# A change to a kernel

A Trainium2 kernel in Tile for eight cores. Each change is traced through the code before it is run; then its result is given, and at the end why.

## The inputs

From the reference program:

~~~python
D_MODEL = 2048
BATCH = 1
SEQ = 512
DEPTH = 1
MEM_LEN = 256
DA_HEADS = 4
DA_HEAD_DIM = 128
DA_V_DIM = 2 * DA_HEAD_DIM
RET_HEADS = 4
RET_QK_DIM = 128
RET_V_DIM = 256
MIX_WIDTH = DA_HEADS * DA_V_DIM + RET_HEADS * RET_V_DIM
COL_SIZES = (
    DA_HEADS * 2 * DA_HEAD_DIM,
    DA_HEADS * 2 * DA_HEAD_DIM,
    DA_HEADS * DA_V_DIM,
    RET_HEADS * RET_QK_DIM,
    RET_HEADS * RET_QK_DIM,
    RET_HEADS * RET_V_DIM,
    RET_HEADS * RET_V_DIM,
)
IN_COLS = sum(COL_SIZES)
XATTN_HEADS = 4
XATTN_HEAD_DIM = D_MODEL // XATTN_HEADS
D_FF = ((8 * D_MODEL + 3 * 256 - 1) // (3 * 256)) * 256
BLOCK = 128
CHUNK = 128
NORM_EPS = 1e-6
NEG_INF = -1e30
kernel_name = "hybrid_diffattn_retention_block"
_drawn_inputs = setup_float32
def setup_float32(seed: int = 0) -> dict:
    key = jax.random.key(0)
    ks = jax.random.split(key, 24)
    f32 = jnp.float32
    def w(k, shape, fan_in):
        return jax.random.normal(k, shape, f32) * fan_in ** -0.5
    def gain(k, shape):
        return 1.0 + 0.02 * jax.random.normal(k, shape, f32)
    return {
        "x": jax.random.normal(ks[0], (BATCH, SEQ, D_MODEL), f32),
        "mem": jax.random.normal(ks[1], (BATCH, MEM_LEN, D_MODEL), f32),
        "norm_mix_g": gain(ks[2], (DEPTH, D_MODEL)),
        "w_in": w(ks[3], (DEPTH, D_MODEL, IN_COLS), D_MODEL),
        "lambda_q1": 0.1 * jax.random.normal(ks[4], (DEPTH, DA_HEAD_DIM), f32),
        "lambda_k1": 0.1 * jax.random.normal(ks[5], (DEPTH, DA_HEAD_DIM), f32),
        "lambda_q2": 0.1 * jax.random.normal(ks[6], (DEPTH, DA_HEAD_DIM), f32),
        "lambda_k2": 0.1 * jax.random.normal(ks[7], (DEPTH, DA_HEAD_DIM), f32),
        "da_subln_g": gain(ks[8], (DEPTH, DA_V_DIM)),
        "w_o": w(ks[9], (DEPTH, MIX_WIDTH, D_MODEL), MIX_WIDTH),
        "norm_x_g": gain(ks[10], (DEPTH, D_MODEL)),
        "norm_mem_g": gain(ks[11], (DEPTH, D_MODEL)),
        "w_xq": w(ks[12], (DEPTH, D_MODEL, D_MODEL), D_MODEL),
        "w_xk": w(ks[13], (DEPTH, D_MODEL, D_MODEL), D_MODEL),
        "w_xv": w(ks[14], (DEPTH, D_MODEL, D_MODEL), D_MODEL),
        "w_xo": w(ks[15], (DEPTH, D_MODEL, D_MODEL), D_MODEL),
        "norm_ffn_g": gain(ks[16], (DEPTH, D_MODEL)),
        "w_gate": w(ks[17], (DEPTH, D_MODEL, D_FF), D_MODEL),
        "w_up": w(ks[18], (DEPTH, D_MODEL, D_FF), D_MODEL),
        "w_down": w(ks[19], (DEPTH, D_FF, D_MODEL), D_FF),
        "norm_f_g": gain(ks[20], (D_MODEL,)),
    }
def setup_float32(seed=0):
    import zlib
    import numpy as np
    out = dict(_drawn_inputs(seed))
    spreads = {}
    factors = {'lambda_q1': 6.996,
     'da_subln_g': 5.815,
     'norm_x_g': 8.0,
     'norm_mem_g': 8.0,
     'norm_ffn_g': 4.615,
     'norm_f_g': 2.872}
    for name, (base, spread) in spreads.items():
        noise = np.random.default_rng([zlib.crc32(name.encode()), seed]).standard_normal(out[name].shape)
        drawn = base * np.exp(spread * noise) if base else spread * noise
        out[name] = __import__('jax').numpy.asarray(drawn.astype(out[name].dtype))
    for name, factor in factors.items():
        out[name] = (out[name] * factor).astype(out[name].dtype)
    return out
def setup_inputs():
    return {k: jnp.asarray(v).astype(jnp.bfloat16) for k, v in setup_float32(0).items()}
~~~

## The kernel

This version passes the check below. Parts that the changes do not touch are left out, as marked.

~~~python
import math
import numpy as np
from concourse import mybir
import concourse.bass as bass
BF = mybir.dt.bfloat16
# ... lines 6 to 11 stand in the diff
G8 = [list(range(8))]
C8 = ("core_a", "core_b", "hbm")
EPS = 1e-6
LAM_INIT = 0.8 - 0.6 * math.exp(-0.3 * 0)
def input_shard_spec():
    return {
        "w_o": (None, None, C8),
        "norm_x_g": (None, C8),
        "w_xq": (None, None, ("core_a", "core_b")),
        "w_xk": (None, None, ("core_a", "core_b")),
        "w_xv": (None, None, C8),
        "w_xo": (None, None, C8),
# ... lines 24 to 52 left out
def kernel(tc, ins, outs):
    nc = tc.nc
    V, S, P, T, Q = nc.vector, nc.scalar, nc.gpsimd, nc.tensor, nc.sync
    tab_d = nc.inline_tensor(_tables().reshape(1024, 648), name="own_tab")
    x2d = ins["x"][0]
    mem2d = ins["mem"][0]
    pid = Q.partition_id()
    pid_a = S.partition_id()
    pid_p = P.partition_id()
# ... lines 62 to 67 left out
    with tc.sbuf_pool(name="sb", bufs=1) as sp, tc.sbuf_pool(name="wk", bufs=2) as wp, \
            tc.psum_pool(name="ps", bufs=4) as pp, tc.psum_pool(name="pf", bufs=2) as pf, \
            tc.psum_pool(name="pt", bufs=2) as pq, \
# ... lines 71 to 77 left out
        class Block:
            def __init__(self, dsts, sems, stream=None, skip=0):
                self.cm = tc.collective(replica_groups=G8, shared_outs=dsts, sems=sems, stream=stream)
                self.cc = self.cm.__enter__()
                self.left = list(self.cc.sems)[skip:]
            def send(self, srcs, dsts, pats):
                r = self.left.pop(0)
                tot = 0
                for s, d, pat in zip(srcs, dsts, pats):
                    tot += self.cc.remote_dma_broadcast_einops(d, s, remote_sem=r, repeat=pat)
                self.cc.wait_inc(r, tot, acquire=list(dsts))
                if not self.left:
                    self.cm.__exit__(None, None, None)
        def collective(srcs, dsts, pats, stream=None):
            Block(list(dsts), 1, stream).send(srcs, dsts, pats)
        xT = sp.tile([128, 16, 512], BF, name="xT", tag="C")
        xg = sp.tile([128, 16, 512], HF, name="xg", tag="U")
        W = sp.tile([128, 16, 768], BF, name="W", tag="A")
        xoT = sp.tile([128, 2, 512], BF, name="xoT")
        gm = sp.tile([128, 2, 16], BF, name="gm")
        wv = ins["w_in"][0].rearrange("(k p) c -> p k c", p=128)
        def load_w(engs, a, b):
            for i, (o, d, w) in enumerate(((0, 0, 256), (1, 256, 128), (2, 384, 128), (3, 512, 256))):
                eng, p = engs[i % len(engs)]
                r, h = p // 4, p % 4
                o = (h * 256 + r * 5120, 1024 + h * 256 + r * (2560 - h * 128),
                     1152 + h * 256 + r * (1920 - h * 128), 2048 + h * 256 + r * 2048)[o]
                eng.dma_start(out=W[:, a:b, d:d + w], in_=wv[:, a:b, bass.ds(o, w)])
        def load_x(a, b):
            Q.dma_start_transpose(out=xT[:, a:b, :], in_=x2d[:, a * 128:b * 128])
# ... lines 108 to 112 left out
        idc = sp.tile([128, 136], F32, name="idc")
        idf, cst = idc[:, 0:128], idc[:, 128:136]
        SQ, PQ, QQ = (S, pid_a), (P, pid_p), (Q, pid)
        load_x(0, 1)
        load_w([SQ, PQ], 0, 1)
        Q.dma_start_transpose(out=gm[:, 0:1, :], in_=ins["norm_mix_g"][0].rearrange("(k p) -> k p", p=128))
        load_x(1, 2)
        load_w([SQ, PQ], 1, 2)
# ... lines 121 to 128 stand in the diff
        smalls = [(lamr[:, i, :], ins[nm][0:1, :]) for i, nm in
                  enumerate(("lambda_q1", "lambda_k1", "lambda_q2", "lambda_k2"))]
        smalls += [(gsub[:], ins["da_subln_g"][0].rearrange("(t p) -> p t", p=128)),
# ... lines 132 to 144 stand in the diff
        wkv = ins["w_xk"][0].rearrange("(k p) c -> p k c", p=128)
        for a in (0, 4, 8, 12):
            Q.dma_start(out=wk[:, a:a + 4], in_=wkv[:, a:a + 4])
# ... lines 148 to 154 stand in the diff
            if len(paced) >= depth:
                tc.add_manual_dep(d.ins, paced[-depth].ins.name, mybir.DependencyInfo(
                    mybir.DependencyClass.Sync, mybir.DependencyReason.DATA), reason="prefetch depth")
            paced.append(d)
        def load_cols(dst, nm, n):
# ... lines 160 to 169 stand in the diff
        V.memset(mean1[:], 1.0 / 2048.0)
# ... lines 171 to 178 stand in the diff
            V.tensor_scalar(out.bitcast(I32), m.bitcast(I32), -0.5, 519526879.0, ALU.mult, ALU.add)
            yield
            for _ in range(2):
                for c in range(w):
                    c = slice(c, c + 1)
                    V.tensor_scalar(t[:, c], out[:, c], out[:, c], m[:, c], ALU.mult, ALU.mult)
                    yield
                for c in range(w):
                    c = slice(c, c + 1)
                    V.scalar_tensor_tensor(out[:, c], t[:, c], 1.5, out[:, c], ALU.add, ALU.mult)
# ... lines 189 to 197 left out
        def diag(r, n, dg=None):
            if dg is None:
                dg = wp.tile([128, 2, 128], F32, name="dg", tag="bt", bufs=3)
            V.tensor_tensor(dg[:, 0:n], idf.unsqueeze(1).to_broadcast([128, n, 128]),
                            r.unsqueeze(2).to_broadcast([128, n, 128]), ALU.mult)
            return dg
        def spread(out, dg, n):
# ... lines 205 to 207 left out
            S.copy(out, bank[:])
        pj = [big() for _ in range(4)] + [fbank() for _ in range(2)]
        acc = sp.tile([128, 512], F32, name="acc", tag="T0")
        accb = wp.tile([128, 512], BF, name="accb", tag="e0")
        def square_group(a, n, first, last):
            sq = wp.tile([128, n, 512], BF, name="sq", tag="rows", bufs=2)
            S.activation(sq[:], xT[:, a:a + n, :], ACT.Square)
            m = n // 2
            while m > 1:
                V.tensor_tensor(sq[:, 0:m], sq[:, 0:m], sq[:, m:2 * m], ALU.add)
                m //= 2
            if first:
                V.tensor_tensor(acc[:], sq[:, 0], sq[:, 1], ALU.add)
            else:
                V.tensor_tensor(acc[:], acc[:], sq[:, 0], ALU.add)
                V.tensor_tensor(accb[:] if last else acc[:], acc[:], sq[:, 1], ALU.add)
        def scale_x(k):
            V.tensor_scalar(xg[:, k, :], xT[:, k, :], gmf[:, 0, k:k + 1], None, ALU.mult)
# ... lines 226 to 251 left out
            scale_x(k)
        square_group(12, 4, False, True)
        ltmp = sp.tile([1, 2, 128], F32, name="ltmp")
        ldot = sp.tile([1, 4], F32, name="ldot")
        for i in range(2):
            V.tensor_tensor_reduce(out=ltmp[:, i, :], in0=lamr[:, 2 * i, :], in1=lamr[:, 2 * i + 1, :],
                                   scale=1.0, scalar=0.0, op0=ALU.mult, op1=ALU.add, accum_out=ldot[:, i:i + 1])
        S.activation(ldot[:, 2:4], ldot[:, 0:2], ACT.Exp)
# ... lines 260 to 265 stand in the diff
                self.ops, self.bufs = {}, bufs
            def op(self, name, eng, dur, deps, fn, base=0.0, take=(), free=(), at=0.0, lat=0.06, pri=None):
                assert name not in self.ops, name
                self.ops[name] = dict(n=name, e=eng, d=dur, deps=list(deps), fn=fn, base=base, take=list(take),
                                      free=list(free), at=at, lat=lat, pri=pri)
            def run(self, tries):
                ops = self.ops
                users = {n: [] for n in ops}
                holders = {}
                for o in ops.values():
                    for d in o["deps"]:
                        users[d].append(o["n"])
                    for pk in o["free"]:
                        holders.setdefault(pk, set()).add(o["n"])
# ... lines 280 to 286 stand in the diff
                rng = np.random.default_rng(1)
                names = list(ops)
                keep = np.array([ops[n]["rank"] if ops[n]["pri"] is None else ops[n]["pri"] for n in names])
                best = None
                for k in range(tries):
                    some = rng.random(len(names)) < (1.0 if k < tries // 4 else 0.1)
                    vals = keep + rng.standard_normal(len(names)) * some * (0.0 if k == 0 else 2.0 if k < tries // 4 else 4.0)
                    got = self.schedule(dict(zip(names, vals)), users, holders)
                    if got is not None and (best is None or got[0] < best[0]):
                        best = got
                        if k >= tries // 4:
                            keep = vals
                        else:
                            first = vals
                    if k == tries // 4 - 1:
                        keep = first
                self.cost, order, self.start = best
                for n in order:
                    ops[n]["fn"]()
            def schedule(self, pri, users, holders):
                ops, hop, bufs = self.ops, self.HOP, self.bufs
                wait = {n: len(set(o["deps"])) for n, o in ops.items()}
                ready = {n for n in ops if wait[n] == 0}
                base = {}
                free_at, end, freed, start = {}, {}, {}, {}
                queue = {p: [] for p in bufs}
                order = []
                while ready:
                    cand = []
                    for n in ready:
                        o = ops[n]
                        t = base.get(n)
                        if t is None:
                            t = o["at"]
                            for d in o["deps"]:
                                t = max(t, end[d] + (o["lat"] if ops[d]["e"] == o["e"] else hop))
                            base[n] = t
                        t = max(t, free_at.get(o["e"], 0.0))
                        need, ok = {}, True
                        for p, key in o["take"]:
                            need[p] = need.get(p, 0) + 1
                            j = len(queue[p]) + need[p] - 1 - bufs[p]
# ... lines 329 to 339 left out
                    t, n = max((c for c in cand if ops[c[1]]["e"] == ops[n0]["e"] and c[0] <= t0 + 0.1),
                               key=lambda c: (pri[c[1]], c[1]))
                    o = ops[n]
                    ready.discard(n)
# ... lines 344 to 346 left out
                    for u in sorted(set(users[n])):
                        wait[u] -= 1
                        if wait[u] == 0:
                            ready.add(u)
                    for p, key in o["take"]:
# ... lines 352 to 358 left out
        plan = Plan(dict(f3=1, ds=2, pl=2, s=2, b=4, f=2, bt=3, e=2, A=2, dgh=2, AT=2, on=2, st=2, so=2, th=1, rows=2))
# ... lines 360 to 363 left out
        def newton(name, w, dep, fn, free=(), base0=0.0):
# ... lines 365 to 369 left out
        box = {}
# ... lines 371 to 431 left out
                box["msq%d" % g] = wp.tile([128, 8, 256], BF, name="msq%d" % g, tag="rows", bufs=2)
# ... lines 433 to 463 left out
        for hf in range(2):
            h = slice(hf * 256, hf * 256 + 256)
            fr = (lambda i: [("b", "pj%d" % i)]) if hf == 1 else (lambda i: [])
            base = 12 - 6 * hf
# ... lines 468 to 474 left out
            ready = ["proj15", "rbx"]
# ... lines 476 to 530 left out
        def expo(i, c):
            n, d = (i + 1) * 128, hs[i]
            d["e%d" % c] = wp.tile([128, 512], HF, name="e%d" % c, tag="e%d" % c)
            S.activation(d["e%d" % c][:, 0:n], d["bt%d" % c][:, 0:n], ACT.Exp, bias=d["st"][:, c:c + 1], scale=-1.0,
                         accum_out=d["st"][:, 4 + c:5 + c])
# ... lines 536 to 558 left out
        def flipped(i):
            d = hs[i]
            d["AT"] = wp.tile([128, 4, 128], HF, name="AT", tag="AT")
            S.copy(d["AT"][:, 0:i + 1, :], d["pt"][:, 0:i + 1, :])
# ... lines 563 to 567 left out
        def square(i):
            d = hs[i]
            jk = wp.tile([128, 256], BF, name="jk", tag="jk", bufs=1)
            d["so"] = wp.tile([128, 2], F32, name="so", tag="so")
            S.activation(jk[:], d["op"][:, 0:256], ACT.Square, scale=1.0 / 16.0, accum_out=d["so"][:, 0:1])
        def raw(i):
            d = hs[i]
            on = d["on"] = wp.tile([128, 256], HF, name="on", tag="on")
            S.copy(on[:], d["op"][:, 0:256])
        def scaling(i):
            d = hs[i]
            d["ds"] = wp.tile([128, 128], HF, name="ds", tag="ds")
            V.tensor_scalar(d["ds"][:], idh[:], d["so"][:, 1:2], None, ALU.mult)
# ... lines 581 to 585 left out
        def mix(i):
            V.tensor_tensor(mixed[i // 2][:, :, (i % 2) * 128:(i % 2) * 128 + 128], hs[i]["pm"][:],
                            Fg[:, :, i * 128:(i + 1) * 128], ALU.mult)
        def heads_out(hf):
            box["mixing"].send([mixed[hf][:]], [mixall[hf][:]], ["R p c f -> S p R c f"])
        for i in range(4):
# ... lines 592 to 594 left out
            lo = [(0.2, 0.34, 0.47, 0.6), (0.2, 0.25, 0.3, 0.36), (0.16, 0.26, 0.37, 0.48)]
            halves = [n + str(x) for x in range(hf + 1) for n in ("q0", "k0", "c1", "k1")]
            op(sl("score"), "pe", 0.11 * w, halves, lambda i=i: score(i), take=bank)
            for c in range(2):
                op("bt%d%d" % (c, i), "v", lo[0][i], [sl("score")], lambda i=i, c=c: biased(i, c), at=8.0,
                   take=[("bt", "bt%d%d" % (c, i))] + ([("st", sl("st"))] if c == 0 else []), free=bank)
                op("ex%d%d" % (c, i), "a", lo[1][i] + 0.05, ["bt%d%d" % (c, i)], lambda i=i, c=c: expo(i, c),
                   free=[("bt", "bt%d%d" % (c, i))], take=[("e", sl("e"))] if c == 0 else [])
            plan.ops["bt1%d" % i]["deps"].append("bt0%d" % i)
            plan.ops["ex1%d" % i]["deps"].append("ex0%d" % i)
            op(sl("td"), "v", lo[0][i], [sl("score")], lambda i=i: decay(i), take=[("A", sl("td"))], free=bank, at=8.0)
            op(sl("rec"), "v", 0.08, ["ex0%d" % i, "ex1%d" % i], lambda i=i: recip(i))
            op(sl("rat"), "v", 0.08, [sl("rec"), "coef"], lambda i=i: ratio(i), lat=0.13)
            op("dg0%d" % i, "v", 0.16, [sl("rat"), "const"], lambda i=i: dgh(i, 0), lat=0.13, take=[("dgh", sl("dg"))])
            op("dg1%d" % i, "v", 0.16, ["dg0%d" % i], lambda i=i: dgh(i, 1), free=[("st", sl("st"))], lat=0.0)
            op(sl("flip"), "pe", 0.17 * w, ["dg1%d" % i, sl("td")], lambda i=i: flip(i), take=[("s", sl("pt"))],
               free=[("e", sl("e")), ("A", sl("td")), ("dgh", sl("dg"))])
            op(sl("AT"), "a", lo[2][i], [sl("flip")], lambda i=i: flipped(i), take=[("AT", sl("AT"))], free=[("s", sl("pt"))])
            op(sl("wg"), "pe", 0.13 * w, [sl("AT")] + ["vv%d" % t for t in range(w)], lambda i=i: weigh(i),
               take=[("b", sl("op"))], free=[("AT", sl("AT"))])
            op(sl("sq"), "a", 0.4, [sl("wg")], lambda i=i: square(i), take=[("so", sl("so"))])
# ... lines 616 to 618 left out
            prev = "n%d.5" % i
            op(sl("on"), "a", 0.36, [sl("wg")], lambda i=i: raw(i), take=[("on", sl("on"))])
            op(sl("ds"), "v", 0.16, [prev, "const"], lambda i=i: scaling(i), take=[("ds", sl("ds"))], free=[("so", sl("so"))], lat=0.13)
            plan.ops[sl("on")]["free"].append(("b", sl("op")))
            plan.ops[sl("sq")]["free"].append(("b", sl("op")))
            op(sl("turn"), "pe", 0.13, [sl("on"), sl("ds")], lambda i=i: turn(i), take=[("s", sl("pm"))],
               free=[("on", sl("on")), ("ds", sl("ds"))])
            op(sl("mix"), "v", 0.33, [sl("turn"), "fg%d" % hf], lambda i=i: mix(i), free=[("s", sl("pm"))],
# ... lines 627 to 633 stand in the diff
        xvall = sp.tile([128, 8, 2, 256], BF, name="xvall", tag="G1")
        xkT = sp.tile([128, 4, 256], HF, name="xkT", tag="M")
        N = sp.tile([128, 8, 256], BF, name="N", tag="N")
        def xk_part(x, g):
            if g == 0:
                box["xk%d" % x] = fbank()[:].rearrange("p (c k) -> p c k", c=2)
            for k in range(2 * g, 2 * g + 2):
                for c in range(2):
                    T.matmul(box["xk%d" % x][:, c, :], wk[:, k, (2 * x + c) * 128:(2 * x + c + 1) * 128], mg[:, k, :],
                             start=(k == 0 and c == 0), stop=(k == 15), skip_group_check=True)
        prev = []
# ... lines 645 to 651 stand in the diff
               free=[("f", "xk%d" % x)])
        def xv_part(c, g):
            if g == 0:
                box["xv%d" % c] = fbank()
            for k in range(4 * g, 4 * g + 4):
                T.matmul(box["xv%d" % c][:, 0:256], wvx[:, k, c * 128:(c + 1) * 128], mg[:, k, :],
                         start=(k == 0), stop=(k == 15))
# ... lines 659 to 665 stand in the diff
        x1 = sp.tile([128, 2, 512], F32, name="x1", tag="T0")
        x2 = sp.tile([128, 2, 512], F32, name="x2", tag="T1")
        x2b = sp.tile([128, 2, 512], BF, name="x2b", tag="T5")
        xD = sp.tile([128, 8224], HF, name="xD", tag="D")
        x1all0 = sp.tile([128, 8, 516], HF, name="x1all0", tag="T2")
        x1all = [x1all0[:], xD[:, 4096:8224].rearrange("p (r f) -> p r f", r=8)]
# ... lines 672 to 683 stand in the diff
            r = sp.tile([128, 2], F32, name="hr" + name)
            run(rsqrt(r[:], ms[:], 2))
# ... lines 686 to 699 stand in the diff
            h, j = x // 2, x % 2
            box["n%d" % x] = fbank()
            for c in range(4):
                T.matmul(box["n%d" % x][:, 0:256], xvall[:, 2 * h + c // 2, c % 2, j * 128:(j + 1) * 128],
                         wxo[:, 4 * h + c, :], start=(c == 0), stop=(c == 3))
        for x in range(8):
            op("n%dmm" % x, "pe", 0.53, ["gotv"], lambda x=x: n_part(x), take=[("f", "n%d" % x)], at=34.0)
            op("n%dcp" % x, "a", 0.36, ["n%dmm" % x], lambda x=x: S.copy(N[:, x, :], box["n%d" % x][:, 0:256]),
               free=[("f", "n%d" % x)])
        def residual_ops(name, hf, mm_deps, parts, mm, res, xt, gcol, dt, send, at=0.0):
# ... lines 710 to 712 left out
            def sum_rows():
                d["ps"] = small([128, 2], F32)
                for t in range(2):
                    for c in range(2):
                        T.matmul(d["ps"][:, t:t + 1], d["sq"][:, c, t * 128:(t + 1) * 128], mean1[:],
# ... lines 718 to 722 left out
            def add(c):
                V.tensor_tensor(xt[:, c, ts], d[c][:, 0:256], res[:, c, ts], ALU.add)
            def square_c(c):
                if c == 0:
                    d["sq"] = wp.tile([128, 2, 256], BF, name="sq" + name, tag="rows", bufs=2)
                S.activation(d["sq"][:, c, :], xt[:, c, ts], ACT.Square)
            def gain(c):
                if c == 0:
                    d["pl"] = wp.tile([128, 516], dt, name="pl" + name, tag="pl")
                V.tensor_scalar(d["pl"][:, c * 256:(c + 1) * 256], xt[:, c, ts], gxf[:, gcol + c:gcol + c + 1], None, ALU.mult)
            for c in range(2):
                last = []
                for g in range(parts):
                    nm = "%smm%d" % (n, c) + ("" if g == parts - 1 else ".%d" % g)
                    op(nm, "pe", 0.53, mm_deps + last, lambda c=c, g=g: mm_c(c, g),
                       take=[("b", "%s%d" % (n, c))] if g == 0 else [], at=at, lat=0.0)
                    last = [nm]
                op("%sadd%d" % (n, c), "v", 0.33, ["%smm%d" % (n, c)], lambda c=c: add(c), free=[("b", "%s%d" % (n, c))])
                op("%ssq%d" % (n, c), "a", 0.31, ["%sadd%d" % (n, c)] + [n + "sq0"] * c, lambda c=c: square_c(c),
                   take=[("rows", n)] if c == 0 else [])
# ... lines 743 to 751 stand in the diff
            def mm(bank, c, g):
                for k in range(4 * g, 4 * g + 4):
                    T.matmul(bank[:, 0:256], wo[:, k, c * 128:(c + 1) * 128], mixall[hf][:, k // 2, k % 2, :],
                             start=(k == 0), stop=(k == 15))
            return mm
        def cross_mm(hf):
            def mm(bank, c, g):
                probs = PTall[hf].rearrange("p (h s) (j t) -> p h j s t", s=2, j=2)
                for k in range(4 * g, 4 * g + 4):
                    T.matmul(bank[:, 0:256].rearrange("p (s t) -> p s t", s=2), N[:, k, c * 128:(c + 1) * 128],
# ... lines 762 to 771 stand in the diff
                op(n + name, eng, dur, [x if x.startswith(("got", "xkT", "score")) else n + x for x in deps], fn, lat=lat, **kw)
            def query(c, g, hf=hf, D=D):
                if c == 0 and g == 0:
                    D["pq"] = big()[:].rearrange("p (c t) -> p c t", c=4)
                    if hf == 0:
                        box["qT"] = sp.tile([128, 2, 4, 128], HF, name="qT", tag="QK")
                    D["qT"] = box["qT"][:, hf]
                for k in range(8 * g, 8 * g + 8):
                    T.matmul(D["pq"][:, c, :], wq[:, k, c * 128:(c + 1) * 128],
                             x1all[hf][:, k // 2, bass.ds((k % 2) * 256 + jt, 128)], start=(k == 0), stop=(k == 15))
            last = []
            for c in range(4):
                for g in range(2):
                    tiny("q%d%d" % (c, g), "pe", 0.53, ["gotu%d" % hf, "score2", "score3"] + last, lambda c=c, g=g, f=query: f(c, g),
                         take=[("b", n + "q")] if c + g == 0 else [], lat=0.0, at=27.5)
                    last = ["q%d%d" % (c, g)]
                if c % 2:
                    tiny("qT%d" % (c // 2), "a", 0.36, last, lambda D=D, c=c: S.activation(
                        D["qT"][:, c - 1:c + 1, :], D["pq"][:, c - 1:c + 1, :], ACT.Copy, scale=512 ** -0.5), free=[("b", n + "q")])
            def scores(g, D=D):
                if g == 0:
                    D["ps"] = big()[:, 0:256]
                for c in (2 * g, 2 * g + 1):
                    T.matmul(D["ps"], D["qT"][:, c, :], xkT[:, c, :], start=(c == 0), stop=(c == 3))
            for g in range(2):
                tiny("s%d" % g, "pe", 0.27, ["qT%d" % g, "xkT%d" % g] + ["s0"] * g, lambda g=g, f=scores: f(g),
                     take=[("b", n)] if g == 0 else [])
            def first_sums(hf=hf, D=D):
                D["ms"] = half_sums(x1all[hf], "a%d" % hf)
                D["r"] = sp.tile([128, 4], F32, name="r%d" % hf)
                D["E"] = wp.tile([128, 256], F32, name="E%d" % hf, tag="f1k", bufs=4)
                D["Pn"] = sp.tile([128, 256], HF, name="Pn%d" % hf)
                D["PT"] = sp.tile([128, 2, 128], HF, name="PT%d" % hf)
            op(n + "sum", "v", 0.1, ["gotu%d" % hf], first_sums)
            newton(n + "r", 1, n + "sum", late(lambda D=D: rsqrt(D["r"][:, 0:1], D["ms"][:, bass.ds(pid_v % 2, 1)], 1)))
            tiny("nm", "v", 0.33, ["s0", "s1"], lambda D=D: V.tensor_reduce(D["r"][:, 1:2], D["ps"], AX.X, ALU.max))
            tiny("sm", "v", 0.07, ["nm", "r5"], lambda D=D: V.tensor_scalar(
                D["r"][:, 2:3], D["r"][:, 1:2], D["r"][:, 0:1], -1.0, ALU.mult, ALU.mult))
            tiny("E", "a", 0.45, ["sm"], lambda D=D: S.activation(
                D["E"][:], D["ps"], ACT.Exp, bias=D["r"][:, 2:3], scale=D["r"][:, 0:1], accum_out=D["r"][:, 3:4]), free=[("b", n)])
            tiny("z", "v", 0.08, ["E"], lambda D=D: V.reciprocal(D["r"][:, 3:4], D["r"][:, 3:4]))
            for j in range(2):
                tiny("Pn%d" % j, "v", 0.2, ["z"], lambda D=D, j=j: V.tensor_scalar(
                    D["Pn"][:, j * 128:(j + 1) * 128], D["E"][:, j * 128:(j + 1) * 128], D["r"][:, 3:4], None, ALU.mult))
            def turned(t, D=D):
                if t == 0:
                    D["pt"] = small([128, 2, 128], HF)
                T.transpose(D["pt"][:, t, :], D["Pn"][:, t * 128:(t + 1) * 128], idh[:])
# ... lines 820 to 834 stand in the diff
        wgu = [wgt, wup]
        gfb = sp.tile([128, 256], BF, name="gfb")
        def load_gu(c0, c1, depth):
            for a in range(0, 16, 4):
# ... lines 839 to 845 stand in the diff
            Q.dma_start(out=gfb[:], in_=ins["norm_f_g"][:].partition_broadcast(128))
        op("gu2", "x", 0.1, ["gu"], more_gu)
        F = {}
        def ffn_tiles():
            F["haD"] = sp.tile([128, 2, 8, 2, 256], BF, name="haD", tag="D")
            F["hC"] = sp.tile([128, 8192], BF, name="hC", tag="C")
            haD, hC = F["haD"], F["hC"]
# ... lines 853 to 863 left out
        def load_down():
            wdA = F["wdA"] = sp.tile([128, 32, 256], BF, name="wdA", tag="B")
            wdB = F["wdB"] = sp.tile([128, 12, 256], BF, name="wdB", tag="G1")
            wdv = ins["w_down"][0].rearrange("(r q) c -> r q c", q=704)
# ... lines 868 to 880 left out
        def hid_tile(hf, t):
            if t % 2 == 0:
                hid[hf][t // 2] = wp.tile([128, 1 if t == 4 else 2, 256], BF, name="hid%d" % t,
                                          tag="hidc" if t == 4 else "hid", bufs=2 if t == 4 else 3)
            return hid[hf][t // 2][:, t % 2, :]
        def xk(hf, k):
            return x2all[hf][:, k // 2, (k % 2) * 256:(k % 2) * 256 + 256]
        def hid_send(hf, t):
            collective([hid[hf][t // 2][:]], [F["hall"][hf][t // 2]], ["R p c f -> S p R c f"])
        def last_send(hf):
            if hf == 1:
                F["hst"][1] = sp.tile([64, 8, 256], BF, name="hst1", tag="G3")
            collective([hid[hf][2][:], hid2[hf][:]], [F["hall"][hf][2], F["hst"][hf][:]],
                       ["R p c f -> S p R c f", "R p f -> S p R f"])
        def repack(hf):
            for e in range(2):
                S.copy(F["hpk"][hf][e * 64:(e + 1) * 64],
                       F["hst"][hf][:].rearrange("p (i e) f -> p i e f", e=2)[:, :, e, :])
        op("tiles", "x", 0.0, ["w1mm0", "w1mm1", "c1s1"] + ["n%dmm" % x for x in range(8)], ffn_tiles)
# ... lines 900 to 903 left out
        for hf in range(2):
            R = {}
            def r_sums(hf=hf, R=R):
                R["ms"] = half_sums(x2all[hf], "b%d" % hf)
                R["r"] = sp.tile([128, 2], F32, name="hrb%d" % hf)
            n = "y%d" % hf
            op(n + "sum", "v", 0.1, ["gotw%d" % hf], r_sums)
            newton(n + "r", 2, n + "sum", late(lambda R=R: rsqrt(R["r"][:], R["ms"][:], 2)))
            def r_diag(R=R):
                R["dg"] = diag(R["r"], 2)
            op(n + "dg", "v", 0.34, [n + "r9"], r_diag, take=[("bt", n)])
# ... lines 915 to 926 left out
        def swiglu_ops(n, hf, rows, cols, pg, pu, rg, ru, dst, bank, deps):
            D = {}
# ... lines 929 to 937 left out
            op(n + "h", "v", 0.33, [n + "sg", n + "us"], lambda: V.tensor_tensor(dst(), D["sg"][:], D["us"][:], ALU.mult),
               lat=0.13, free=[("f3", n)])
# ... lines 940 to 942 left out
        def hidden_part(hf, t, i, g):
            if i + g == 0:
                box["h"][hf, t] = fbank()
            for k in range(4 * g, 4 * g + 4):
                T.matmul(box["h"][hf, t][:, i * 256:(i + 1) * 256], wgu[i][:, k, t * 128:(t + 1) * 128], xk(hf, k),
                         start=(k == 0), stop=(k == 15))
        def last_part(hf, g):
            if g == 0:
                box["h"][hf, 5] = fbank()
            for k in range(4 * g, 4 * g + 4):
                T.matmul(box["h"][hf, 5][:, 0:256], F["wgx"][:, k, :], xk(hf, k), start=(k == 0), stop=(k == 15))
        def last_dst(hf):
            hid2[hf] = wp.tile([64, 256], BF, name="hid2", tag="hid2")
            return hid2[hf][:]
        HB = -40.0
        order = []
        for hf in range(2):
            for t in range(5):
                n = "h%d%d" % (hf, t)
                last = order[-1:]
                for i in range(2):
                    for g in range(4):
                        x = "%s.%d%d" % (n, i, g)
                        op(x, "pe", 0.53, ["gotw%d" % hf] + last, lambda hf=hf, t=t, i=i, g=g: hidden_part(hf, t, i, g),
                           take=[("f", n)] if i + g == 0 else [], base=HB, lat=0.0, at=(52.0, 52.0, 68.0, 68.0, 80.0)[t],
                           pri=30 if hf == 0 else None)
                        last = [x]
                order += last
                B = lambda hf=hf, t=t: box["h"][hf, t]
                swiglu_ops(n, hf, 128, 256, lambda B=B: B()[:, 0:256], lambda B=B: B()[:, 256:512],
                           lambda hf=hf: F["rb2t"][:, hf], lambda hf=hf: F["rb2t"][:, hf],
                           lambda hf=hf, t=t: hid_tile(hf, t), ("f", n), last)
                if t % 2 == 1:
                    op("snd" + n, "p", 0.5, [n + "h", "h%d%dh" % (hf, t - 1), "tiles", "sendw1"] + (["late"] if hf else []),
                       lambda hf=hf, t=t: hid_send(hf, t), base=HB)
            n = "h%d5" % hf
            last = order[-1:]
            for g in range(4):
                x = "%s.%d" % (n, g)
                op(x, "pe", 0.53, ["gotw%d" % hf, "wgx0", "wgx1"] + last, lambda hf=hf, g=g: last_part(hf, g),
                   take=[("f", n)] if g == 0 else [], base=HB, lat=0.0)
                last = [x]
            order += last
            B = lambda hf=hf: box["h"][hf, 5]
            swiglu_ops(n, hf, 64, 256, lambda B=B: B()[0:64, 0:256], lambda B=B: B()[64:128, 0:256],
                       lambda hf=hf: F["rb2t"][0:64, hf], lambda hf=hf: F["rb2t"][64:128, hf],
                       lambda hf=hf: last_dst(hf), ("f", n), last)
            op("snd" + n, "p", 0.5, [n + "h", "h%d4h" % hf, "tiles", "sndh%d3" % hf] + (["rep0"] if hf else []),
               lambda hf=hf: last_send(hf), base=HB)
            if hf == 0:
                op("late", "x", 0.0, order[-1:] + ["tiles"], late_tiles)
                op("rep0", "a", 1.2, ["sndh05"], lambda: repack(0), at=0.0)
                plan.ops["rep0"]["at"] = 93.0
        plan.goals = ["gotw0", "gotw1"]
        plan.run(160)
        x3 = [None] * 4
        psd = [None] * 4
        def down(tt):
            hf, t = tt // 2, tt % 2
            tq = slice(t * 128, (t + 1) * 128)
            ps = psd[tt] = big()
            for r in range(8):
                for c in range(5):
                    lhs = F["hall"][hf][c // 2][:, r, c % 2, tq]
                    T.matmul(ps[:, 0:256], lhs, wd(r * 5 + c), start=(r == 0 and c == 0), stop=False)
            for c in range(2):
                T.matmul(ps[:, c * 128:(c + 1) * 128], x2b[:, c, tt * 128:(tt + 1) * 128], idh[:],
                         start=False, stop=False, skip_group_check=True)
            for i in range(4):
                T.matmul(ps[:, 0:256], F["hpk"][hf][:, i, tq], wd(40 + i), start=False, stop=(i == 3))
        def share(tt):
# ... lines 1014 to 1034 stand in the diff
        down(1)
        share(1)
        store(0)
        down(2)
# ... lines 1039 to 1044 stand in the diff
~~~

## The check

Each version is built for the chip and then run in the instruction-level simulator with its race detector on. The run must end, and the outputs must be finite and agree with the reference within bounds. A version can fail by a data race, a semaphore race, a deadlock, NaN or inf, wrong values, a read of memory that it has not written, or a refusal by the build. The simulator fills memory that was never written with NaN and refuses most reads of bytes that still belong to an earlier tile. Tile gives a tile its slot at its first write; tiles of one tag take their slots in the order in which the code first writes them, while other ready work may be reordered; a deadlock over slots is found when the kernel is built.

## Change 1, to the kernel above

~~~diff
--- before.py
+++ after.py
@@ -6,6 +6,7 @@
 HF = mybir.dt.float16
 F32 = mybir.dt.float32
 I32 = mybir.dt.int32
+U16 = mybir.dt.uint16
 ACT = mybir.ActivationFunctionType
 ALU = mybir.AluOpType
 AX = mybir.AxisListType
@@ -121,8 +122,9 @@
         load_x(2, 4)
         load_w([SQ, PQ], 2, 4)
         load_x(4, 8)
-        load_w([QQ], 4, 8)
+        load_w([PQ], 4, 8)
         load_x(8, 12)
+        Q.dma_start_transpose(out=gm[:, 1:2, :], in_=ins["norm_mem_g"][0].rearrange("(k p) -> k p", p=128))
         load_w([QQ], 8, 12)
         load_x(12, 16)
         load_w([QQ], 12, 16)
@@ -132,13 +134,12 @@
                    (gxb[:, 0:2], ins["norm_x_g"][0].rearrange("(t p) -> p t", p=128)),
                    (gxb[:, 2:4], ins["norm_ffn_g"][0].rearrange("(t p) -> p t", p=128))]
         for o, i in smalls:
-            Q.dma_start(out=o, in_=i)
+            P.dma_start(out=o, in_=i)
         tabv = tab_d[bass.ds(pid * 128, 128), :]
         Q.dma_start(out=idc[:], in_=tabv[:, 512:648])
         memT = sp.tile([128, 16, 256], BF, name="memT", tag="G0")
         for a in (0, 8):
             Q.dma_start_transpose(out=memT[:, a:a + 8, :], in_=mem2d[:, a * 128:(a + 8) * 128])
-        Q.dma_start_transpose(out=gm[:, 1:2, :], in_=ins["norm_mem_g"][0].rearrange("(k p) -> k p", p=128))
         Q.dma_start_transpose(out=xoT[:], in_=x2d[:, bass.ds(pid * 256, 256)])
         Q.dma_start(out=tab, in_=tabv[:, 0:512])
         wk = sp.tile([128, 16, 512], BF, name="wk", tag="D")
@@ -148,7 +149,6 @@
         wq = sp.tile([128, 16, 512], BF, name="wq", tag="B")
         wC = sp.tile([128, 2, 16, 256], BF, name="wC", tag="C")
         wo, wxo = wC[:, 0], wC[:, 1]
-        wvx = sp.tile([128, 16, 256], BF, name="wvx", tag="G1")
         paced = []
         def bulk(out, in_, depth=2):
             d = Q.dma_start(out=out, in_=in_)
@@ -160,10 +160,6 @@
             src = ins[nm][0].rearrange("(k p) c -> p k c", p=128)
             for a in range(0, 16, n):
                 bulk(dst[:, a:a + n], src[:, a:a + n])
-        load_cols(wvx, "w_xv", 8)
-        load_cols(wo, "w_o", 8)
-        load_cols(wq, "w_xq", 4)
-        load_cols(wxo, "w_xo", 4)
         ones = sp.tile([128, 128], F32, name="ones")
         V.memset(ones[:], 1.0)
         mean1 = sp.tile([128, 1], BF, name="mean1")
@@ -171,8 +167,8 @@
         gmf = sp.tile([128, 2, 16], F32, name="gmf")
         V.tensor_copy(gmf[:, 0, :], gm[:, 0, :])
         def rsqrt(out, ms, w):
-            m = wp.tile([128, 4], F32, name="nm", tag="nm")
-            t = wp.tile([128, 4], F32, name="nt", tag="nt")
+            m = wp.tile([128, 4], F32, name="nm", tag="nm", bufs=5)
+            t = wp.tile([128, 4], F32, name="nt", tag="nt", bufs=5)
             m, t = m[:, 0:w], t[:, 0:w]
             V.tensor_scalar(m, ms, -0.5, -0.5 * EPS, ALU.mult, ALU.add)
             yield
@@ -260,6 +256,11 @@
         lam1 = sp.tile([1, 1], F32, name="lam1")
         V.scalar_tensor_tensor(lam1[:], ldot[:, 2:3], LAM_INIT, ldot[:, 3:4], ALU.add, ALU.subtract)
         proj(12)
+        wvx = sp.tile([128, 16, 256], BF, name="wvx", tag="U")
+        load_cols(wo, "w_o", 8)
+        load_cols(wvx, "w_xv", 8)
+        load_cols(wq, "w_xq", 4)
+        load_cols(wxo, "w_xo", 4)
         class Plan:
             HOP = 0.2
             def __init__(self, bufs):
@@ -280,7 +281,7 @@
                 def rank(n):
                     o = ops[n]
                     if "rank" not in o:
-                        o["rank"] = max([o["base"]] + [rank(u) + self.HOP for u in users[n]]) + o["d"]
+                        o["rank"] = max([o["base"]] + [rank(u) + (ops[u]["lat"] if ops[u]["e"] == o["e"] else self.HOP) for u in users[n]]) + o["d"]
                     return o["rank"]
                 for n in ops:
                     rank(n)
@@ -627,7 +628,7 @@
                base=0)
         def open_heads():
             box["mixing"] = Block([mixall[0][:], mixall[1][:]], 2, stream=0)
-        op("ready", "p", 1.0, [], open_heads, at=6.5, base=90)
+        op("ready", "p", 1.0, ["fg0"], open_heads, at=6.5, base=90)
         for hf in range(2):
             op("send%d" % hf, "p", 0.1, ["ready"] + ["send0"] * hf + ["mix%d" % (2 * hf), "mix%d" % (2 * hf + 1)], lambda hf=hf: heads_out(hf))
         xvT = sp.tile([128, 2, 256], BF, name="xvT")
@@ -645,7 +646,7 @@
         for x in range(2):
             for g in range(8):
                 op("xk%d%d" % (x, g), "pe", 0.53, prev + [mgs[g]], lambda x=x, g=g: xk_part(x, g),
-                   at=(9.6, 11.2, 12.8, 14.4)[g // 2], take=[("f", "xk%d" % x)] if g == 0 else [], lat=0.0)
+                   at=(6.5, 8.1, 9.7, 11.3)[g // 2], take=[("f", "xk%d" % x)] if g == 0 else [], lat=0.0)
                 prev = ["xk%d%d" % (x, g)]
             op("xkT%d" % x, "v", 0.6, prev + ["rbm"], lambda x=x: V.tensor_tensor(
                 xkT[:, 2 * x:2 * x + 2, :], box["xk%d" % x], rbm[:].unsqueeze(1).to_broadcast([128, 2, 256]), ALU.mult),
@@ -659,7 +660,7 @@
         for c in range(2):
             for g in range(4):
                 op("xv%d%d" % (c, g), "pe", 0.53, prev + mgs, lambda c=c, g=g: xv_part(c, g), base=0,
-                   at=(15.8, 15.8, 17.4, 17.4)[g], take=[("f", "xv%d" % c)] if g == 0 else [], lat=0.0)
+                   at=(16.0, 16.0, 17.6, 17.6)[g], take=[("f", "xv%d" % c)] if g == 0 else [], lat=0.0)
                 prev = ["xv%d%d" % (c, g)]
             op("xvT%d" % c, "v", 0.34, prev + ["rbm"], lambda c=c: V.tensor_tensor(
                 xvT[:, c, :], box["xv%d" % c][:, 0:256], rbm[:], ALU.mult), free=[("f", "xv%d" % c)], base=0)
@@ -672,12 +673,9 @@
         PTall = [xD[:, i * 2048:(i + 1) * 2048].rearrange("p (r f) -> p r f", r=8) for i in range(2)]
         x2all = [sp.tile([128, 8, 516], BF, name="x2all%d" % i, tag=("G0" if i == 0 else "G2")) for i in range(2)]
         cs = [dict() for _ in range(2)]
-        def hilo(pl, o, ms, n):
-            V.tensor_copy(pl[:, o:o + n], ms)
-            V.tensor_tensor(pl[:, o + n:o + 2 * n], ms, pl[:, o:o + n], ALU.subtract)
         def half_sums(every, name):
             ms = wp.tile([128, 2], F32, name="hss" + name, tag="hss")
-            V.tensor_reduce(ms[:], every[:, :, 512:516].rearrange("p r (h t) -> p t r h", h=2), AX.XY, ALU.add)
+            V.tensor_reduce(ms[:], every[:, :, 512:516].bitcast(F32).rearrange("p r t -> p t r"), AX.X, ALU.add)
             return ms
         def half_stats(every, name):
             ms = half_sums(every, name)
@@ -686,14 +684,14 @@
             return r
         def sending(name, deps, dur, fn, base=0.0):
             op("send" + name, "p", 0.1, deps, fn)
-            op("net" + name, "net", dur, ["send" + name], lambda: None)
-            op("got" + name, "land" + name, 1.3, ["net" + name], lambda: None, base=base)
+            op("net" + name, "net", dur + 0.7, ["send" + name], lambda: None)
+            op("got" + name, "land" + name, 0.4, ["net" + name], lambda: None, base=base)
         def open_cross():
-            box["cross"] = Block([xvall[:], x1all[0], x1all[1], PTall[0], PTall[1], x2all[0][:]], 6, stream=1)
+            box["cross"] = Block([xvall[:], x1all[0], x1all[1]], 3, stream=1)
         def open_second():
-            box["second"] = Block([x2all[1][:]], 1, stream=0)
+            box["second"] = Block([PTall[0], PTall[1], x2all[0][:], x2all[1][:]], 4, stream=0)
         last_heads = ["wg%d" % i for i in range(4)] + ["fg0", "fg1"]
-        op("open2", "p", 1.0, ["send1", "xv13", "xk17"] + last_heads, open_cross)
+        op("open2", "p", 1.0, ["send1", "xk17", "xk07"] + last_heads, open_cross)
         sending("v", ["open2", "xvT0", "xvT1"], 2.9, lambda: box["cross"].send(
             [xvT[:]], [xvall[:]], ["R p c f -> S p R c f"]))
         def n_part(x):
@@ -743,9 +741,8 @@
                 op("%spl%d" % (n, c), "v", 0.26, ["%sadd%d" % (n, c)] + [n + "pl0"] * c, lambda c=c: gain(c), lat=0.13,
                    take=[("pl", n)] if c == 0 else [])
             op(n + "sum", "pe", 0.05, [n + "sq0", n + "sq1"], sum_rows, take=[("s", n + "sum")], free=[("rows", n)])
-            op(n + "hi", "v", 0.07, [n + "sum", n + "pl0"], lambda: V.tensor_copy(d["pl"][:, 512:514], d["ps"][:]))
-            op(n + "lo", "v", 0.07, [n + "hi"], lambda: V.tensor_tensor(
-                d["pl"][:, 514:516], d["ps"][:], d["pl"][:, 512:514], ALU.subtract), free=[("s", n + "sum")], lat=0.13)
+            op(n + "lo", "v", 0.07, [n + "sum", n + "pl0"], lambda: V.tensor_copy(
+                d["pl"][:, 512:516].bitcast(F32), d["ps"][:]), free=[("s", n + "sum")])
             sending(n, [n + "lo", n + "pl1"] + send[1], 2.94, lambda: send[0](d["pl"]), base=(20, 0)[hf])
             plan.ops["send" + n]["free"].append(("pl", n))
         def out_mm(hf):
@@ -762,10 +759,10 @@
                              probs[:, k // 2, k % 2], start=(k == 0), stop=(k == 7))
             return mm
         for hf in range(2):
-            plan.op("netm%d" % hf, "net", 2.9, ["send%d" % hf], lambda: None)
-            plan.op("gotm%d" % hf, "landm%d" % hf, 1.3, ["netm%d" % hf], lambda: None)
+            plan.op("netm%d" % hf, "net", 3.6, ["send%d" % hf], lambda: None)
+            plan.op("gotm%d" % hf, "landm%d" % hf, 0.4, ["netm%d" % hf], lambda: None)
             residual_ops("u", hf, ["gotm%d" % hf], 4, out_mm(hf), xoT, x1, 0, HF,
-                         (lambda pl, hf=hf: box["cross"].send([pl[:]], [x1all[hf]], ["R p f -> S p R f"]), ["open2"]), at=20.6)
+                         (lambda pl, hf=hf: box["cross"].send([pl[:].bitcast(U16)], [x1all[hf].bitcast(U16)], ["R p f -> S p R f"]), ["open2"]), at=20.4)
             n = "c%d" % hf
             D = cs[hf]
             def tiny(name, eng, dur, deps, fn, lat=0.13, n=n, **kw):
@@ -820,15 +817,15 @@
             for t in range(2):
                 tiny("T%d" % t, "pe", 0.1, ["Pn%d" % t] + ["T0"] * t, lambda t=t, f=turned: f(t), take=[("s", n + "pt")] if t == 0 else [])
             tiny("PT", "v", 0.2, ["T0", "T1"], lambda D=D: V.tensor_copy(D["PT"][:], D["pt"][:]), free=[("s", n + "pt")])
-            sending("p%d" % hf, [n + "PT", "sendu%d" % hf], 1.46, lambda D=D, hf=hf: box["cross"].send(
+            sending("p%d" % hf, [n + "PT", "open3"], 1.46, lambda D=D, hf=hf: box["second"].send(
                 [D["PT"][:].rearrange("p t f -> p (t f)")], [PTall[hf]], ["R p f -> S p R f"]))
             residual_ops("w", hf, ["gotp%d" % hf] + ["n%dcp" % x for x in range(8)], 2, cross_mm(hf), x1, x2, 2, BF,
-                         (lambda pl, hf=hf: box["second" if hf else "cross"].send(
-                             [pl[:]], [x2all[hf][:]], ["R p f -> S p R f"]), ["open3"] if hf else []))
+                         (lambda pl, hf=hf: box["second"].send(
+                             [pl[:].bitcast(U16)], [x2all[hf][:].bitcast(U16)], ["R p f -> S p R f"]), ["open3"]))
             op("x2b%d" % hf, "a", 0.6, ["w%dadd0" % hf, "w%dadd1" % hf], lambda ts=slice(hf * 256, hf * 256 + 256): S.copy(
                 x2b[:, :, ts], x2[:, :, ts]), base=-20)
         plan.ops["sendu1"]["deps"].append("sendu0")
-        op("open3", "p", 0.5, ["sendw0", "sendp1", "u0mm1"], open_second)
+        op("open3", "p", 1.0, ["sendu0", "sendu1", "sendv", "xv13", "xv03", "u0mm0", "u0mm1"], open_second)
         plan.ops["sendp1"]["deps"] += ["sendp0"]
         wgt = sp.tile([128, 16, 704], BF, name="wgt", tag="A")
         wup = sp.tile([128, 16, 704], BF, name="wup", tag="U")
@@ -839,7 +836,7 @@
                 for i, nm in enumerate(("w_gate", "w_up")):
                     bulk(wgu[i][:, a:a + 4, c0:c1],
                          ins[nm][0].rearrange("(k p) c -> p k c", p=128)[:, a:a + 4, c0:c1], depth)
-        op("gu", "x", 0.1, ["proj15"], lambda: load_gu(0, 256, 2), at=20.0)
+        op("gu", "x", 0.1, ["proj15", "xv13"], lambda: load_gu(0, 256, 2), at=20.0)
         def more_gu():
             load_gu(256, 512, 2)
             load_gu(512, 704, 2)
@@ -1014,21 +1011,27 @@
             ps = psd[tt]
             pl = wp.tile([128, 258], BF, name="plf", tag="plf")
             jk = wp.tile([128, 256], BF, name="jkf", tag="jk", bufs=1)
-            fs = wp.tile([128, 1], F32, name="fs", tag="fs")
-            S.activation(jk[:], ps[:, 0:256], ACT.Square, scale=2048 ** -0.5, accum_out=fs[:])
-            V.tensor_tensor(pl[:, 0:256], ps[:, 0:256], gfb[:], ALU.mult)
-            hilo(pl, 256, fs[:], 1)
+            S.activation(jk[:], ps[:, 0:256], ACT.Square, scale=2048 ** -0.5, accum_out=pl[:, 256:258].bitcast(F32))
+            last = V.tensor_tensor(pl[:, 0:256], ps[:, 0:256], gfb[:], ALU.mult)
             x3[tt] = wp.tile([128, 8, 258], BF, name="x3", tag="rows", bufs=2)
-            collective([pl[:]], [x3[tt][:]], ["R p f -> S p R f"], stream=tt % 2)
-        def store(tt):
+            collective([pl[:].bitcast(U16)], [x3[tt][:].bitcast(U16)], ["R p f -> S p R f"], stream=tt % 2)
+            return last
+        def store(tt, hold=False):
             ss = wp.tile([128, 2], F32, name="fss", tag="fss")
-            V.tensor_reduce(ss[:, 0:1], x3[tt][:, :, 256:258], AX.XY, ALU.add)
+            V.tensor_reduce(ss[:, 0:1], x3[tt][:, :, 256:258].bitcast(F32), AX.XY, ALU.add)
             run(rsqrt(ss[:, 1:2], ss[:, 0:1], 1))
             ot = sp.tile([128, 8, 256], BF, name="ot%d" % (tt % 2), tag=("T0", "U")[tt % 2])
             dst = outs[0][0][tt * 128:(tt + 1) * 128, :].rearrange("p (r f) -> p r f", r=8)
             for a in (0, 4):
                 V.tensor_scalar(ot[:, a:a + 4], x3[tt][:, a:a + 4, 0:256], ss[:, 1:2], None, ALU.mult)
-                Q.dma_start(out=dst[:, a:a + 4], in_=ot[:, a:a + 4])
+                if not hold:
+                    Q.dma_start(out=dst[:, a:a + 4], in_=ot[:, a:a + 4])
+            def rest(after):
+                for a in (0, 4):
+                    i = Q.dma_start(out=dst[:, a:a + 4], in_=ot[:, a:a + 4])
+                    tc.add_manual_dep(i.ins, after.ins.name, mybir.DependencyInfo(
+                        mybir.DependencyClass.Sync, mybir.DependencyReason.DATA), reason="exchange first")
+            return rest
         down(0)
         share(0)
         repack(1)
@@ -1039,6 +1042,6 @@
         share(2)
         store(1)
         down(3)
-        store(2)
-        share(3)
+        rest = store(2, True)
+        rest(share(3))
         store(3)
~~~

### Trace

**Step 1. Hunks in the diff's order.**
1. `U16` is added.
2. The `load_w` for k 4..8 goes to the gpsimd queue, and the `gm[:, 1:2]` transpose moves earlier on sync.
3. `smalls` go to gpsimd.
4. `wvx` moves from tag G1 to U, and its loads move after `proj(12)` in the order wo, wvx, wq, wxo.
5. Tags `nm` and `nt` get `bufs=5`.
6. `rank` uses `lat` between ops of one engine.
7. `ready` waits on `fg0`.
8. The `at` times of xk and xv change.
9. `hilo` goes; `half_sums` reads fp32 through a bitcast.
10. `cross` has 3 sems; `second` has 4, with PTall and both x2all.
11. `open2` trades xv13 for xk07; `open3` gets new deps.
12. The `hi`/`lo` pair becomes one fp32 copy, and sends are bitcast to U16.
13. `gu` waits on xv13.
14. `share` and `store` carry fp32 sums; the stores of tile 2 are held behind `share(3)`.

**Step 2. Early loads.** `load_w([PQ], 4, 8)` takes `eng, p = engs[i % 1]`, so all four pieces use P with `pid_p`, a register of that engine. W k 4..8 is written once, as before. The smalls keep both operands; a plain DMA is legal from gpsimd. The moved transpose stays on sync, the same stream as `load_x` and `memT`, so no second transposing stream appears. The only printed reader above it is `gmf[:, 0, :]` from `gm[:, 0, :]`, a different half. Nothing is lost here.

**Step 3. Tag U: can wvx take the slot of xg, and wup that of wvx?** First writes in code order are xg (by `scale_x`), wvx (after `proj(12)`), wup (in `load_gu`), then ot1. wvx must wait for all readers of xg, the projection matmuls, some perhaps emitted later by the plan as `proj15`. These need W and xg, not wvx, wq, wo or wxo. With depth 2, paced entries are wo 0, wo 1, wvx 0, wvx 1, wq 0 and so on: wvx 0 waits on wo 0, and wq 0 on wvx 0. wo waits for xT's readers. No projection lies behind these DMAs, so no cycle forms.

For wup: a `gu` emitted before the last xv matmul would put wup's write into the shared paced chain ahead of a reader of wvx. `op("gu", "x", 0.1, ["proj15", "xv13"]` forbids that. The xv ops chain through `prev`: xv00..xv03, xv10..xv13, so xv13 is last. wvx is 16·256·2 = 8192 bytes, below wup's 22528, so U does not grow. G1 keeps xvall at 8192 bytes.

**Step 4. nm and nt.** Each tile is 16 bytes a partition; three more slots of two tags are a few hundred bytes at most. Only `rsqrt` is printed with these tags. More slots relax slot waits.

**Step 5. Does open2 still cover its outputs?** Its destinations are xvall (G1), x1all0 (T2), and x1all[1] inside xD (D). D was held by wk, whose readers are xk00..xk07 and xk10..xk17; `"xk17", "xk07"` name both ends. G1 no longer holds wvx, so dropping xv13 leaves no printed reader behind. T2's earlier holder is in left-out lines; `last_heads` is still there.

**Step 6. Semaphore count of the blocks.** `cross` has 3: sendv, sendu0, sendu1. Each pops one, and the third empties `left` and exits. `second` has 4: sendp0, sendp1, sendw0, sendw1, the last exiting. `open3` depends on sendu0, sendu1 and sendv, so cross is closed first. Stream 0 was last used by `mixing`, whose two sends precede open2 through `send1`, and open2 precedes sendv. No semaphore is popped twice or left over.

**Step 7. Could open3 form a cycle or open too soon?** sendp0 now waits for sendu1, which waits for u1 and gotm1, on the mixing side; none of that depends on a p send. x2all0 is in G0, first held by memT, and x2all1 in G2, whose earlier holder is left out. xv13 and xv03 end the reads of the memory activations; u0mm0 and u0mm1 end the first half of the output product. sendu1 follows u1mm0 and u1mm1 by add, square, sum and `lo`. PTall is xD columns 0..4095 and x1all[1] is 4096..8223, disjoint. A peer's PTall write follows this core's opening of second, which follows xk17 through open2.

**Step 8. Bitcasts of the rows.** `pl` is 516 two-byte elements; columns 512..515 start at byte 1024 and make two fp32, matching `d["ps"]` of [128, 2]. In x1all0, row r starts at 1032·r, a multiple of 4, and its sums are at +1024. x1all[1] starts at byte 8192, aligned too. The view is [128, 8, 2], rearranged to `p t r` and reduced over X: 8 terms into [128, 2]. The former layout hi0 hi1 lo0 lo1 is gone from writer and reader alike. The `lo` op waits on `pl0`, where `pl` is created, and on `sum`; it frees the small bank. The send waits on `lo` and `pl1`. The copy from PSUM to SBUF with fp32 is legal. Both ends of each transfer are U16, so no cast arises and raw bits travel.

**Step 9. Final exchange.** In `share`, `accum_out` is pl columns 256..257, byte 512, one fp32; VectorE writes 0..255, disjoint. x3 rows are 516 bytes, so row 7 starts at 3612 and its sum is at 4124, a multiple of 4. `store` reduces [128, 8, 1] over XY to one value. All eight rows come from the collective before the read.

**Step 10. Held store.** `store(2, True)` writes ot0 into T0 after the DMAs of `store(0)`. `share(3)` returns the VectorE multiply; `i` depends on `after`, the direction in which `bulk` makes `d` depend on an earlier DMA. That multiply needs only down(3) and gfb, not ot0. x3[3] takes the rows slot of x3[1], read in `store(1)`. ot1 of tile 3 waits for tile 1's DMA, which is not held. No ring of waits closes.

**Step 11. Plan.** `ready` on `fg0` would hang only if fg0 came after mixing; fg feeds `mix`, which feeds the sends. The defining lines of fg0 are left out. `rank` reads `lat`, set for every op in `Plan.op`. The new ranks shift the order, but `schedule` respects deps and slot counts. No printed use of `hilo` or of an op named `hi` remains.

**Step 12. Weighing.** No fault was found. The riskiest new access is wup's write over wvx in U, closed by `["proj15", "xv13"]`; next is second's opening over G0 and G2, where part of the holders is unseen but the listed deps fit. The forecast is a pass.

Verdict before the run: it passes the check (chance of passing: 79 in 100).

### Result

The version passed the check.

## Why change 1 passed

A near version deadlocked:

~~~text
concourse.bass_interp.DeadlockException: Deadlock detected!
Tile sq_295 (needed by I-296, InstActivation from kernel.py::215) is waiting for a slot of tag 'rows' of pool 'wk' (bufs=2); all of that tag's slots are held by sq_250, sq_286.
Tile wC_182 (needed by I-184, InstDMACopy from kernel.py::155) is waiting for a slot of tag 'C' of pool 'sb' (bufs=1); all of that tag's slots are held by xT_121.
If the tiles on a line above must be live at the same time, raise bufs= for their tag or give some of them another tag.
Core 0, ins I-185, InstDMACopy from kernel.py::155 deadlocked waiting for instruction I-184, InstDMACopy from kernel.py::155 to start in instruction I-185
[cut]
~~~

From that version to this one:

~~~diff
--- before.py
+++ after.py
@@ -150,5 +150,4 @@
         wC = sp.tile([128, 2, 16, 256], BF, name="wC", tag="C")
         wo, wxo = wC[:, 0], wC[:, 1]
-        wvx = sp.tile([128, 16, 256], BF, name="wvx", tag="U")
         paced = []
         def bulk(out, in_, depth=2):
@@ -162,8 +161,4 @@
             for a in range(0, 16, n):
                 bulk(dst[:, a:a + n], src[:, a:a + n])
-        load_cols(wo, "w_o", 8)
-        load_cols(wvx, "w_xv", 8)
-        load_cols(wq, "w_xq", 4)
-        load_cols(wxo, "w_xo", 4)
         ones = sp.tile([128, 128], F32, name="ones")
         V.memset(ones[:], 1.0)
@@ -262,4 +257,9 @@
         V.scalar_tensor_tensor(lam1[:], ldot[:, 2:3], LAM_INIT, ldot[:, 3:4], ALU.add, ALU.subtract)
         proj(12)
+        wvx = sp.tile([128, 16, 256], BF, name="wvx", tag="U")
+        load_cols(wo, "w_o", 8)
+        load_cols(wvx, "w_xv", 8)
+        load_cols(wq, "w_xq", 4)
+        load_cols(wxo, "w_xo", 4)
         class Plan:
             HOP = 0.2
~~~

The fragile place is tag U, bufs=1. `xg` and `wvx` share it, and Tile gives slots in the order in which the code first writes them. Here `wvx = sp.tile([128, 16, 256], BF, name="wvx", tag="U")` and its loads stand after `proj(12)`, so the `scale_x` writes of `xg` come first. `wo`, which needs slot C, then waits for the readers of `xT`, and those that are printed stand above it.

The near version had the loads ahead of `scale_x`. There `wvx` came first in U, so `xg` had to wait for it. The first `wvx` load follows `wo` on the sync queue and, at depth 2, waits for the first `wo` load. That load needs C, held by `xT`, whose readers include `V.tensor_scalar(xg[:, k, :], xT[:, k, :]`. The ring is `xg`, `wvx`, `wo`, `xT`, `xg`.

The message prints one link outright: `wC_182` waits for tag C, held by `xT_121`. I-185, likely the second `wo` load, waits for I-184 to start. `sq_295` lacks a rows slot likely because the VectorE adds that release `sq_250` and `sq_286` stand behind a blocked `scale_x`. The printed part of the message names neither `xg` nor U; that link comes from the code and Tile's slot rule. The deadlock left no program for a chip.

The trace in hindsight. The forecast was right. Step 3 decided it: it lists `xg` before `wvx` in U and finds no projection behind the loads, though it does not spell out the ring through `xT`.

Step 2 is false in "The only printed reader above it": the `gmf[:, 0, :]` copy stands below the moved transpose. Step 10 is false in "needs only down(3) and gfb": the multiply writes `pl`, tag `plf`, so it also needs a slot of that tag. Neither changes the outcome.

Step 3 guessed that some projections are emitted later. Steps 5, 7, 11 and 12 rested partly on unseen lines: the earlier holders of T2 and G2, and the definition of `fg0`. The pass settles these doubts for the build and the simulator.

To carry over. When a prefetched tile moves to a tag shared with an earlier working tile, compare the code order of their first writes. Then follow the prefetch's queue and pacing waits, to see whether they reach a tile whose release needs the working tile.
